# A change to a kernel

A Trainium2 kernel in raw Bass. Each change is traced through the code before it is run; then its result is given, and at the end why.

## The inputs

From the reference program:

~~~python
D_MODEL = 1024
BATCH = 1
SEQ = 512
DEPTH = 2
N_MEM = 256
NORM_EPS = 1e-6
A_HEAD_DIM = 64
A_WIDTH = D_MODEL // 2
A_HEADS = A_WIDTH // A_HEAD_DIM
A_DECAY_LORA = 64
A_ICLR_LORA = 64
A_GATE_LORA = 128
A_COLS = 3 * A_WIDTH + A_DECAY_LORA + A_ICLR_LORA + A_GATE_LORA
A_GN_EPS = 64e-5
B_HEAD_DIM = 64
B_WIDTH = D_MODEL // 2
B_HEADS = B_WIDTH // B_HEAD_DIM
B_COLS = 4 * B_WIDTH
RET_CHUNK = 128
ROPE_BASE = 10000.0
HYB_COLS = A_COLS + B_COLS
C_HEAD_DIM = 64
C_V_DIM = 2 * C_HEAD_DIM
C_HEADS = D_MODEL // C_V_DIM
Q_BLOCK = 128
REL_BUCKETS = 32
REL_MAX_DIST = 128
X_HEADS = 4
X_HEAD_DIM = D_MODEL // X_HEADS
D_FF = 4 * D_MODEL
N_EVEN = (DEPTH + 1) // 2
N_ODD = DEPTH // 2
MEM_LEN = 256
EPS = 1e-6
NEG_INF = -1e30
FORCE_SCORE = 1e4
POOL_WIDTH = D_MODEL // 2
POOL_WINDOWS = (2, 4, 8, 16)
POOL_GROUPS = len(POOL_WINDOWS)
POOL_GROUP_DIM = POOL_WIDTH // POOL_GROUPS
DN_WIDTH = D_MODEL - POOL_WIDTH
DN_HEAD_DIM = 128
DN_HEADS = DN_WIDTH // DN_HEAD_DIM
def setup_inputs(seed=0):
    out = dict(first_inputs(seed))
    for name, value in second_inputs(seed + 1).items():
        if name != "x":
            out[name + "_2"] = value
    return out
def setup_inputs(seed=0):
    import zlib
    import numpy as np
    out = dict(_drawn_inputs(seed))
    spreads = {}
    factors = {'mem_norm_w': 8.0,
     'norm_cross_w': 8.0,
     'rwkv_w2': 5.689,
     'rwkv_ln_w': 6.351,
     'rwkv_ln_b': 4.937,
     'ret_ln_w': 5.169,
     'diff_lq1': 5.17,
     'diff_lq2': 8.0,
     'diff_ln_w': 6.114,
     'a_o_norm_2': 3.269,
     'c_ln_2': 3.265,
     'c_pe_k_2': 8.0,
     'c_pe_v_2': 2.906,
     'xa_ln_2': 8.0,
     'xa_mem_ln_2': 6.455}
    for name, (base, spread) in spreads.items():
        noise = np.random.default_rng([zlib.crc32(name.encode()), seed]).standard_normal(out[name].shape)
        drawn = base * np.exp(spread * noise) if base else spread * noise
        out[name] = jnp.asarray(drawn.astype(out[name].dtype))
    for name, factor in factors.items():
        out[name] = (out[name] * factor).astype(out[name].dtype)
    return out
~~~

## The kernel

This version passes the check below. Parts that the changes do not touch are left out, as marked.

~~~python
from contextlib import ExitStack, contextmanager
from functools import partial
import math
import numpy as np
import concourse.bass as bass
from concourse import mybir
F32 = mybir.dt.float32
F32R = mybir.dt.float32r
ACT = mybir.ActivationFunctionType
ALU = mybir.AluOpType
AX = mybir.AxisListType
P = 128
D = 1024
T = 512
M = 256
KD = D // P
NT = T // P
NM = M // P
FF = 4 * D
# ... lines 20 to 25 left out
SPLIT = 2
# ... lines 27 to 38 left out
    G = FF // 512
# ... lines 40 to 74 left out
        for _, _, _, nk, _, _, padded in blocks:
# ... lines 76 to 84 left out
    out, at = {}, 0
# ... lines 86 to 93 left out
    row, col = (i % CH)[:, None], np.arange(CH)[None, :]
# ... lines 95 to 143 left out
    def __init__(self, sem):
        self.sem, self.total, self.base = sem, 0, 0
    def up(self, n=1, times=1):
        self.total += n * times
        return n
    def at(self, n):
        return self.base + n
class Core:
    def __init__(self, nc, ctx, dram):
        self.nc, self.ctx, self.dram = nc, ctx, dram
        self.signals, self.uses = {}, {}
        self.where, _ = place_blocks(weight_plan())
        self.blocks = [b for stage_blocks in self.where.values() for b in stage_blocks]
        self.vec_at, nvec = vector_plan()
        sb = lambda name, shape, dt=F32: ctx.enter_context(nc.sbuf_tensor(name, shape, dt))
        self.ps = ctx.enter_context(nc.psum_tensor("ps", [P, 8, 512], F32))
        self.hT = sb("hT", [P, KD, T])
        self.raw = [sb(f"w_raw{s}", [P, BW]) for s in range(RAW)]
        self.whi = [sb(f"w_hi{s}", [P, BW], F32R) for s in range(SPLIT)]
        self.wlo = [sb(f"w_lo{s}", [P, BW], F32R) for s in range(SPLIT)]
        self.masks = sb("masks", [P, 3, P])
        self.tri = sb("tri", [P, 10, CH])
        self.vec = sb("vec", [P, nvec])
# ... lines 167 to 170 left out
        self.before = self.tri[:, 0, :]
# ... lines 172 to 180 left out
    def counter(self, name):
        if name not in self.signals:
            self.signals[name] = Signal(self.ctx.enter_context(self.nc.semaphore(name)))
        return self.signals[name]
    def v(self, name, col=0):
# ... lines 186 to 197 stand in the diff
        s.base = s.total
        return s
# ... lines 200 to 204 left out
    def link(self, eng, ins, done):
        ins.then_inc(done.sem, done.up())
        eng.wait_ge(done.sem, done.total)
    def load_block(self, sp, b, source=None, width=None, at=None):
# ... lines 209 to 233 left out
    shape = list(ap.shape)
    return ap.unsqueeze(axis).broadcast_to(shape[:axis] + [n] + shape[axis:])
class Tables:
    def __init__(self, c, signal, *loads):
        self.c, self.loads = c, loads
        self.landed = c.begin(signal)
    def issue(self, sp):
        for dst, name in self.loads:
# ... lines 242 to 244 left out
def linear(c, name, x_hi, x_lo, n_tok, forms, act_evac=None, dve_evac=None, norm=None, side=None, tables=None, beside=None):
    blocks = c.where[name]
    shapes, tile = [], 0
    for (b, _, width), form in zip(blocks, forms):
# ... lines 249 to 253 left out
    for _, _, t0, n in shapes:
# ... lines 255 to 259 left out
        parts = [range(KD * i // n, KD * (i + 1) // n) for i in range(n)]
# ... lines 261 to 266 left out
    late = norm and norm.late
    with c.stage("linear_tile_taken", "linear_tile_scaled") as (block, taken, scaled):
# ... lines 269 to 274 left out
            def _(sp):
                side.load(sp)
            @block.gpsimd
            def _(pool):
                side.lo_parts(pool)
# ... lines 280 to 288 left out
        def _(pe):
            for i, ((b, _, _), (form, w, t0, n)) in enumerate(zip(blocks, shapes)):
# ... lines 291 to 293 left out
                for j in range(n):
# ... lines 295 to 297 left out
                    if form == "T":
                        out = c.ps[:, t % 4, 0:n_tok]
                        pairs = [(whi[:, k, P * j:P * j + P], x_hi[:, k, :], wlo[:, k, P * j:P * j + P], x_lo[:, k, :])
                                 for k in range(KD)]
                    else:
# ... lines 303 to 312 stand in the diff
                        norm.late_products(pe, t)
                if i in pe_side:
# ... lines 315 to 348 left out
        def _(act):
            work(act, c.make_hi, act_evac, act_side, late and (norm.late_roots, norm.late_row), None, beside and beside.act)
        @block.vector
        def _(dve):
            work(dve, c.make_lo, dve_evac, dve_side, late and (norm.late_sums, lambda dve: None), scale, beside and beside.dve)
class InverseRoots:
    def __init__(self, c, sums, dim, eps, col):
        self.c, self.sums, self.dim, self.eps = c, sums, dim, eps
        self.var, self.std, self.r, self.half, self.rstd = (col[:, i, :] for i in range(5))
        self.summed, self.var_ready, self.root_ready, self.step, self.ready = \
            (c.begin(n) for n in ("sum_ready", "var_ready", "root_ready", "root_step", "rstd_ready"))
    def root(self, act):
        act.wait_ge(self.var_ready.sem, self.var_ready.at(1))
        act.activation(self.std, self.var, ACT.Sqrt).then_inc(self.root_ready.sem, self.root_ready.up())
# ... lines 363 to 371 left out
class TokenRoots:
    def __init__(self, c, name, sums, dim, eps, col, turn=0):
        self.c, self.sums, self.dim, self.eps, self.turn = c, sums, dim, eps, turn
        self.var, self.std, self.r, self.half, self.rstd = col
        open_signal = c.counter if turn else c.begin
        self.var_ready, self.root_ready, self.step = (open_signal(f"{name}_{part}") for part in ("var_ready", "root_ready", "root_step"))
    def variance(self, dve):
        dve.tensor_scalar(self.var, self.sums, 1.0 / self.dim, self.eps, ALU.mult, ALU.add).then_inc(self.var_ready.sem, self.var_ready.up())
    def root(self, act):
        act.wait_ge(self.var_ready.sem, self.var_ready.at(self.turn + 1))
        act.activation(self.std, self.var, ACT.Sqrt).then_inc(self.root_ready.sem, self.root_ready.up())
    def refine(self, dve):
        c = self.c
        dve.wait_ge(self.root_ready.sem, self.root_ready.at(self.turn + 1))
        c.link(dve, dve.reciprocal(self.r, self.std), self.step)
# ... lines 387 to 396 stand in the diff
        c = self.c
        self.roots = InverseRoots(c, c.ps[:, 4, 0:self.n_tok // P], D, EPS, self.col)
        self.landed, self.square, self.added, self.spread, self.normed, self.hi_ready, self.lo_pool, self.lo_dve = \
# ... lines 400 to 408 stand in the diff
    def squares(self, tiles, act):
# ... lines 410 to 417 stand in the diff
        for k in tiles[tiles[0] == 0:]:
            dve.wait_ge(self.square.sem, self.square.at(k + 1))
            self.c.link(dve, dve.tensor_tensor(first, first, self.buf[:, k, 0:self.n_tok], ALU.add), self.added)
    def sums(self, pe):
        pe.wait_ge(self.added.sem, self.added.at(KD - 1))
        for p in range(self.n_tok // P):
            mm = pe.matmul(self.c.ps[:, 4, p:p + 1], self.buf[:, 0, P * p:P * p + P], self.c.ones[:, 0:1], start=True, stop=True)
        mm.then_inc(self.roots.summed.sem, self.roots.summed.up())
    def spread_roots(self, pe):
        pe.wait_ge(self.roots.ready.sem, self.roots.ready.at(1))
        for p in range(self.n_tok // P):
            mm = pe.matmul(self.c.ps[:, 5, P * p:P * p + P], self.col[:, 4, p:p + 1].broadcast_to([P, P]), self.c.ident, start=True, stop=True)
        mm.then_inc(self.spread.sem, self.spread.up())
    def lo_part(self, eng, k, done):
        eng.wait_ge(self.hi_ready.sem, self.hi_ready.at(k + 1))
# ... lines 433 to 447 stand in the diff
            self.lo_part(dve, KD - 1, self.lo_dve)
    def hi_parts(self, tiles, act):
        for k in tiles:
            act.wait_ge(self.normed.sem, self.normed.at(k + 1))
            act.activation(self.hi[:, k, :], self.buf[:, k, 0:self.n_tok], ACT.Copy).then_inc(self.hi_ready.sem, self.hi_ready.up())
    def lo_parts(self, pool):
        for k in range(self.POOL):
            self.lo_part(pool, k, self.lo_pool)
# ... lines 456 to 464 left out
    def late_products(self, pe, t):
        if t == 1:
            self.sums(pe)
        elif t == 2:
# ... lines 469 to 528 stand in the diff
    def late_row(self, act):
        act.wait_ge(self.spread.sem, self.spread.at(1))
        act.activation(self.row, self.c.ps[:, 5, 0:self.n_tok], ACT.Copy).then_inc(self.row_ready.sem, self.row_ready.up())
        act.activation(self.row1, self.c.ps[:, 6, 0:self.n_tok], ACT.Copy).then_inc(self.row_ready.sem, self.row_ready.up())
    def late_sums(self, dve):
        for i, buf in enumerate((self.buf2, self.buf)):
# ... lines 535 to 537 left out
        first, second = self.pair
# ... lines 539 to 560 left out
    def normalise_source(self, dve, tiles):
        dve.wait_ge(self.row_ready.sem, self.row_ready.at(2))
        for k in tiles:
            dve.scalar_tensor_tensor(self.src[:, k, :], self.src[:, k, :], self.first_weight(k), self.row1, ALU.mult, ALU.mult) \
               .then_inc(self.normed.sem, self.normed.up())
def add_to_residual(c):
    def evac(dve, t, psum, done):
        dve.tensor_tensor(c.hT[:, t, :], c.hT[:, t, :], psum, ALU.add).then_inc(done.sem, done.up())
    return evac
class Split:
# ... lines 571 to 596 stand in the diff
    tile0 = c.tile_done.total
    ends, tiles = [], 0
    for n in range(4 * G):
        tiles += 2 if n < 2 or (n < 4 * G - 2 and n % 4 >= 2) else 4
# ... lines 601 to 614 stand in the diff
                    for g in (1, 2):
# ... lines 616 to 629 left out
            def _(act):
# ... lines 631 to 652 left out
                norm.late_roots(act)
                c.make_hi(act, b0 + 2, BW)
                norm.late_row(act)
# ... lines 656 to 664 stand in the diff
                    b = b0 + n(1)
                    dve.wait_ge(c.hi_made.sem, at(lambda g: b0 + n(g) + 1))
                    dve.tensor_tensor(c.wlo[b % SPLIT][:, :], c.raw[b % RAW][:, :],
                                      c.whi[b % SPLIT][:, :].bitcast(F32), ALU.subtract).then_inc(c.lo_made.sem, 1)
# ... lines 669 to 697 left out
                c.make_lo(dve, b0 + 1, BW)
                norm.late_sums(dve)
                c.make_lo(dve, b0 + 2, BW)
# ... lines 701 to 709 stand in the diff
                def weights(at, n, k):
                    b = b0 + n(1)
                    pe.wait_ge(c.lo_made.sem, at(lambda g: b0 + n(g) + 1))
                    return [w[b % SPLIT][:, :].rearrange("p (k w) -> p k w", k=k) for w in (c.whi, c.wlo)]
                def hidden(at, n, before):
                    for j in range(2):
                        whi, wlo = weights(at, lambda g: n(g) + j, KD)
                        for i in range(2):
                            t = 2 * j + i
                            if before:
                                pe.wait_ge(relu_ready.sem, at(lambda g: relu_ready.at(4 * g + t + 1)))
# ... lines 721 to 730 stand in the diff
                def back(g, at, n, before):
                    for j in range(2):
                        whi, wlo = weights(at, lambda g: n(g) + j, 4)
# ... lines 734 to 748 left out
                    back(g, at, lambda g: 4 * g + 4, g > 0)
# ... lines 750 to 761 stand in the diff
    with c.memory() as sb2:
        mem_norm = Norm(c, sb2("x_mem", [P, KD, M]), M, mem_weight, m_hi, m_lo, sb2("norm_buf", [P, KD, M]), sb2("norm_col", [P, 5, NM]),
                        source=c.dram[mem_name])
# ... lines 765 to 774 left out
    with c.memory() as sb2:
        linear(c, name + "_kv", m_hi, m_lo, M, ["T"] * 4 + ["N"] * 4, act_evac=kv_evac,
               side=Norm(c, c.hT, T, weight, x_hi, x_lo, sb2("norm_buf", [P, KD, T]), sb2("norm_col", [P, 5, NT])))
    qT = y
# ... lines 779 to 785 stand in the diff
    last = len(units) - 1
# ... lines 787 to 886 left out
def head_norm(c, y, n, heads, dim, eps, buf, center=False, gain=None, gate=None, out=None):
    w = P // heads
    N = n * NT * heads
# ... lines 890 to 892 left out
        col = sb("head_col", [P, 5, N])
        roots = InverseRoots(c, c.ps[:, 0, 0:N], dim, eps, col)
# ... lines 895 to 917 left out
        def _(act):
            for j in range(n):
                if center:
                    act.wait_ge(centered.sem, centered.at(j + 1))
                act.activation(buf[:, j, :], y[:, j, :], ACT.Square).then_inc(square.sem, square.up())
# ... lines 923 to 930 left out
        def _(act):
            roots.root(act)
# ... lines 933 to 947 left out
def diff_mixer(c, cross):
    H, lam_init = 8, 0.8 - 0.6 * math.exp(-0.3)
    with c.memory() as sb:
        o = sb("d_o", [P, H, T])
        gain = sb("d_gain", [P, 1])
        with c.memory() as sb2:
# ... lines 954 to 957 left out
            def evac(act, t, psum, done):
                if t < 8:
                    ins = act.activation(qT[:, t, :], psum, ACT.Copy, scale=HD ** -0.5)
                elif t < 16:
                    ins = act.activation(kT[:, t - 8, :], psum, ACT.Copy)
                else:
                    b, i = divmod(t - 16, NT)
# ... lines 965 to 974 stand in the diff
    FLIPS = 7
    def __init__(self, c, sb, bias, neg_lam, gain, H, lam_init):
# ... lines 977 to 1054 left out
    sums, col = sb("d_sums", [P, NT * H]), sb("d_col", [P, 5, NT * H])
# ... lines 1056 to 1061 left out
        roots = [TokenRoots(c, "delta0", sums[:, b], P, EPS, [col[:, k, b] for k in range(5)], turn=n) for n, b in enumerate(BATCHES)]
# ... lines 1063 to 1218 left out
        def _(pe):
            for p in range(NT):
                for j in range(4):
                    mm = pe.transpose(c.ps[:, p, P * j:P * j + P], src[:, j, P * p:P * p + P], c.ident)
                mm.then_inc(turned.sem, turned.up())
        @block.scalar
        def _(act):
            for p in range(NT):
                act.wait_ge(turned.sem, turned.at(p + 1))
                act.activation(dst[:, p, :], c.ps[:, p, :], ACT.Copy).then_inc(taken.sem, taken.up())
# ... lines 1229 to 1331 left out
    def sp(self, sp, i):
        if i == 0:
            self.head_tables.issue(sp)
# ... lines 1335 to 1366 left out
        elif i in (1, 2):
# ... lines 1368 to 1468 left out
            def _(pe):
                for j in range(4):
                    pe.matmul(c.ps[:, j, :], g2[:, P * j:P * j + P], gd, start=True, stop=True).then_inc(gate_ready.sem, gate_ready.up())
# ... lines 1472 to 1543 left out
        left, right, _, _ = kinds[n // NT]
        if n >= 2:
            pe.wait_ge(masked.sem, masked.at(n - 1))
        for h, j, rows, _ in heads:
# ... lines 1548 to 1554 left out
        dst = kinds[n // NT][3][n % NT].rearrange("p (b i) t -> p b i t", b=2)
# ... lines 1556 to 1678 left out
    def __init__(self, c, tables, q, k, rotary, swap, xi, zeta, other, kz, qx):
        self.c, self.tables, self.q, self.k, self.rotary, self.swap, self.xi, self.zeta = c, tables, q, k, rotary, swap, xi, zeta
        self.other, self.kz, self.qx = other, kz, qx
        self.swapped, self.part, self.rotated, self.turned, self.kz_ready = (c.begin(n) for n in ("swapped", "sin_part", "rotated", "turned", "kz_ready"))
    def sp(self, sp, i):
        pass
    def act(self, act, i):
        pass
# ... lines 1687 to 1730 left out
        buf = sb("norm_buf", [P, KD, T])
# ... lines 1732 to 1749 left out
        state, faded = sb("t_state", [P, NT - 1, 4, P]), sb("t_faded", [P, 4, P])
        weighted = [sb(f"t_weighted{i}", [P, H, P]) for i in range(2)]
        sums, col = sb("t_sums", [P, NT, H]), sb("t_col", [P, NT, 5, H])
# ... lines 1753 to 1805 left out
            def _(pool):
                pool.memset(state[:, :, :, :], 0.0).then_inc(state_set.sem, state_set.up())
# ... lines 1808 to 1867 left out
    def __init__(self, c, y_pool, u, s1, s2, inv, edge, w, norm):
        self.c, self.x, self.u, self.s1, self.s2, self.inv, self.edge, self.w, self.norm = c, y_pool, u, s1, s2, inv, edge, w, norm
        self.tables = Tables(c, "nsa_tables_landed", (inv[:, :, :], "pool_inv"), (w[:, :, :], "pool_w"))
        self.step, self.x_ready, self.done, self.scaled = (c.begin(n) for n in ("step", "x_ready", "y_done", "scaled"))
    def sp(self, sp, i):
        if i == 1:
            self.tables.issue(sp)
# ... lines 1875 to 1880 left out
    def act(self, act, i):
        if i == 6:
            for g in range(4):
                act.wait_ge(self.done.sem, self.done.at(g + 1))
                act.activation(self.x[:, g, :], self.c.ps[:, 4 + g, :], ACT.Copy, scale=self.c.v("a_pool_scale_2", g)).then_inc(self.scaled.sem, self.scaled.up())
# ... lines 1886 to 1893 left out
        for g, (src, dst) in enumerate(((u, s1), (s1, s2), (s2, s1), (s1, s2))):
# ... lines 1895 to 1907 left out
def pool_delta_mixer(c, y):
    H, W = 4, 4
    y_dn = y[:, 4:8, :]
    with c.memory() as sb:
        gate = sb("g_gate", [P, H, T])
        ab = sb("g_ab", [8, T])
# ... lines 1914 to 1928 stand in the diff
                    dve.memset(pad[:, :, 0:W - 1], 0.0).then_inc(edge_set.sem, edge_set.up())
            tap, silu = c.begin("tap_done"), c.begin("silu_done")
            def evac(act, t, psum, done):
# ... lines 1932 to 1946 left out
            def convolve(dve, t, psum, done):
                n = t - 4
                if 0 <= n < 12:
                    dve.wait_ge(done.sem, done.at(t + 1))
                    for j in range(W):
# ... lines 1952 to 1954 left out
                        else:
                            ins = dve.scalar_tensor_tensor(qkv[:, n, :], pad[:, n % RING, j:j + T], w, qkv[:, n, :], ALU.mult, ALU.add)
# ... lines 1957 to 1962 stand in the diff
        with c.memory() as sb2:
# ... lines 1964 to 1987 left out
def delta_prepare(c, sb, ab, q, k, v, d, d_beta, tok_w, tok_v, tok_k, chunk_decay, carry, q_root):
    H, N = 4, T // CH
# ... lines 1990 to 1994 left out
    cols, root_cols = sb("g_cols", [P, 3 * 16 + H * N]), sb("g_roots", [P, 5, 32])
# ... lines 1996 to 1998 left out
    roots = TokenRoots(c, "delta0", c.ps[:, 0, 0:32], 1, EPS, [root_cols[:, n, :] for n in range(5)])
# ... lines 2000 to 2007 left out
        def _(sp):
            sp.dma_start(pick[:, :, :], c.dram["pick_row"]).then_inc(landed.sem, landed.up(16))
            sp.dma_start(ab_consts[:, :], c.dram["delta_consts"]).then_inc(landed.sem, landed.up(16))
            sp.wait_ge(landed.sem, landed.at(32))
# ... lines 2012 to 2117 left out
        def _(pool):
            pool.wait_ge(decay_step.sem, decay_step.at(3))
            pool.tensor_tensor(d[:, :, :], d[:, :, :], bc(c.upto, 1, 4 * H), ALU.mult).then_inc(masked.sem, masked.up())
def delta_chunks(c, sb, work, q, tT, attnT, u0, wT, tok_w, tok_v, tok_k, chunk_decay, carry, q_root, o_buf, gate, y):
    H = 4
# ... lines 2123 to 2147 left out
        def _(dve):
            for p in range(NT):
                dve.wait_ge(u0_done.sem, u0_done.at(p + 1))
                dve.tensor_copy(u0[:, p, :], c.ps[:, p % 2, :]).then_inc(u0_taken.sem, u0_taken.up())
    o = o_buf.rearrange("p h t -> p (h t)").rearrange("p (n v) -> p n v", v=2 * P)
    square, sums, col = sb("g_square", [P, 2, 2, P]), sb("g_sums", [P, 2 * T // CH]), sb("g_o_col", [P, 5, 2 * T // CH])
# ... lines 2154 to 2161 left out
        roots = [TokenRoots(c, f"delta{b}", sums[:, by_run(b)], P, EPS, [col[:, k, by_run(b)] for k in range(5)]) for b in range(2)]
        pairs = [(hh, g) for hh in range(2) for g in range(2)]
        head = lambda hh, g: slice(P * (2 * g + hh), P * (2 * g + hh) + P)
        at = lambda hh: slice(P * hh, P * hh + P)
# ... lines 2166 to 2274 left out
def nsa_mixer(c, cross):
    with c.memory() as sb:
        q = sb("n_q", [P, 8, T])
        with c.memory() as sb2:
# ... lines 2279 to 2290 left out
                def _(dve):
                    dve.memset(kvc[:, NSA_GROUPS, :], 0.0).then_inc(cleared.sem, cleared.up())
            def evac(act, t, psum, done):
# ... lines 2294 to 2306 left out
                else:
                    dst, i = (vs, t - 15) if t < 19 else (vw, t - 21)
                    ins = act.activation(dst[:, i, :], psum[:, 0:256], ACT.Copy)
# ... lines 2310 to 2319 stand in the diff
        output_and_cross(c, sb, "c_out", q, cross)
class Compressed:
    def __init__(self, c, sb, tables, w1, w2, any_key, kvc, q, gates, gates_by_token, ckT, cv, cprobT):
# ... lines 2323 to 2326 left out
        self.row = NSA_HEADS * N_CMP
        self.room = sb("n_cprob", [P, NT * self.row + CH])
# ... lines 2329 to 2336 left out
    def sp(self, sp, i):
        if i == 0:
            self.bias_table.issue(sp)
# ... lines 2340 to 2377 left out
        elif i in (8, 9):
# ... lines 2379 to 2414 left out
        elif i in (8, 9):
# ... lines 2416 to 2452 left out
        elif i in (8, 9):
# ... lines 2454 to 2464 left out
    at = lambda s, m: slice(2 * m + s, 2 * m + s + 1)
# ... lines 2466 to 2590 left out
        Norm(c, c.hT, T, weight, None, None, sb("norm_buf", [P, KD, T]), sb("norm_col", [P, 5, NT])).emit(block)
# ... lines 2592 to 2594 left out
def hybrid(c, mixers, out_name, cross):
    with c.memory() as sb:
        y = sb("hyb_y", [P, KD, T])
        mixers(c, y)
        output_and_cross(c, sb, out_name, y, cross)
def program(nc, dram, stop=99):
    with ExitStack() as ctx:
        c = Core(nc, ctx, dram)
        with c.stage("tables_landed") as (block, landed):
            @block.sync
            def _(sp):
                sp.dma_start(c.hT[:, :, :], dram["x"]).then_inc(landed.sem, landed.up(16))
                sp.dma_start(c.vec[:, :], dram["vectors"]).then_inc(landed.sem, landed.up(16))
                sp.dma_start(c.masks[:, :, :], dram["masks"]).then_inc(landed.sem, landed.up(16))
                sp.dma_start(c.tri[:, :, :], dram["tri"]).then_inc(landed.sem, landed.up(16))
# ... lines 2610 to 2626 stand in the diff
            step()
        with c.stage("out_stored") as (block, stored):
            @block.sync
            def _(sp):
                sp.dma_start(dram["out"], c.hT[:, :, :]).then_inc(stored.sem, stored.up(16))
                sp.wait_ge(stored.sem, stored.at(16))
def pack_weights(inputs):
    parts = []
    for blocks in weight_plan().values():
        for name, layer, row, nk, col, n, padded in blocks:
# ... lines 2637 to 2642 left out
    cols = []
# ... lines 2644 to 2651 left out
    tiles = lambda a: np.ascontiguousarray(a[0].T.reshape(KD, P, -1).transpose(1, 0, 2))
# ... lines 2653 to 2656 left out
    arrays["mem"] = tiles(inputs["mem"])
    arrays["mem_2"] = tiles(inputs["mem_2"])
# ... lines 2659 to 2670 left out
def build(nc, shapes, stop=99):
    dram = {}
    for name, shape in shapes.items():
        dram[name] = nc.dram_tensor(f"in_{name}", shape, F32, kind="ExternalInput").ap()
    dram["bias_rows"] = nc.dram_tensor("bias_rows", (8, T + P), F32, kind="Internal").ap()
    dram["out"] = nc.dram_tensor("out_h", (P, KD, T), F32, kind="ExternalOutput").ap()
# ... lines 2677 to 2686 left out
~~~

## The check

Each version is built for the chip and then run in the instruction-level simulator with its race detector on. The run must end, and the outputs must be finite and agree with the reference within bounds. A version can fail by a data race, a semaphore race, a deadlock, NaN or inf, wrong values, a read of memory that it has not written, or a refusal by the build. The simulator fills memory that was never written with NaN and refuses most reads of bytes that still belong to an earlier tile.

## Change 1, to the kernel above

~~~diff
--- before.py
+++ after.py
@@ -186,12 +186,12 @@
         at = self.vec_at[name][0] + col
         return self.vec[:, at:at + 1]
     @contextmanager
-    def memory(self):
+    def memory(self, side="left"):
         with ExitStack() as ctx:
             def sb(name, shape, dt=F32):
                 self.uses[name] = self.uses.get(name, 0) + 1
                 name = name if self.uses[name] == 1 else f"{name}_{self.uses[name]}"
-                return ctx.enter_context(self.nc.sbuf_tensor(name, shape, dt))
+                return ctx.enter_context(self.nc.sbuf_tensor(name, shape, dt, side=side))
             yield sb
     def begin(self, name):
         s = self.counter(name)
@@ -303,10 +303,12 @@
                         out = c.ps[:, t % 4, 0:w]
                         pairs = [(x_hi[:, k, P * j:P * j + P], whi[:, k, :], x_lo[:, k, P * j:P * j + P], wlo[:, k, :])
                                  for k in range(KD)]
-                    products = [m for a, x, al, xl in pairs for m in ((a, x), (a, xl), (al, x))]
+                    products = [m for a, x, al, xl in pairs for m in ((a, x), (al, x), (a, xl))]
                     for n_m, (a, x) in enumerate(products):
                         if norm and t == 0 and n_m % 3 == 0:
-                            norm.wait_split(pe, n_m // 3)
+                            norm.parts.wait_hi(pe, n_m // 3)
+                        elif norm and t == 0 and n_m % 3 == 2:
+                            norm.parts.wait_lo(pe, n_m // 3)
                         mm = pe.matmul(out, a, x, start=n_m == 0, stop=n_m == len(products) - 1)
                     mm.then_inc(c.tile_done.sem, c.tile_done.up())
                     if late:
@@ -387,10 +389,70 @@
         c.link(dve, dve.scalar_tensor_tensor(self.half, self.r, -0.5, self.r, ALU.mult, ALU.mult), self.step)
         c.link(dve, dve.tensor_tensor(self.half, self.half, self.var, ALU.mult), self.step)
         c.link(dve, dve.scalar_tensor_tensor(self.rstd, self.half, 1.5, self.r, ALU.add, ALU.mult), self.step)
+class Parts:
+    def __init__(self, c, src, weight, hi, lo):
+        self.c, self.src, self.weight, self.hi, self.lo = c, src, weight, hi, lo
+        self.hi_ready, self.lo_ready = c.begin("x_hi_ready"), c.begin("x_lo_ready")
+    def hi_part(self, act, k):
+        scale = self.weight(k) if self.weight else 1.0
+        act.activation(self.hi[:, k, :], self.src[:, k, :], ACT.Copy, scale=scale).then_inc(self.hi_ready.sem, self.hi_ready.up())
+    def lo_part(self, dve, k):
+        hi = self.hi[:, k, :].bitcast(F32)
+        dve.wait_ge(self.hi_ready.sem, self.hi_ready.at(k + 1))
+        if self.weight:
+            ins = dve.scalar_tensor_tensor(self.lo[:, k, :], self.src[:, k, :], self.weight(k), hi, ALU.mult, ALU.subtract)
+        else:
+            ins = dve.tensor_tensor(self.lo[:, k, :], self.src[:, k, :], hi, ALU.subtract)
+        ins.then_inc(self.lo_ready.sem, self.lo_ready.up())
+    def wait_hi(self, pe, k):
+        pe.wait_ge(self.hi_ready.sem, self.hi_ready.at(k + 1))
+    def wait_lo(self, pe, k):
+        pe.wait_ge(self.lo_ready.sem, self.lo_ready.at(k + 1))
+class Ahead(Parts):
+    EARLY = KD - 1
+    def __init__(self, c, weight, pair=None, place=None):
+        if place is None:
+            self.scope = c.memory("right")
+            sb = self.scope.__enter__()
+            self.room = sb("a_x_hi", [P, KD, T], F32R), sb("a_x_lo", [P, KD, T], F32R), sb("a_both", [P, KD])
+        else:
+            self.scope, self.room = place.scope, place.room
+        hi, lo, self.both = self.room
+        self.pair = pair
+        super().__init__(c, c.hT, (lambda k: self.both[:, k:k + 1]) if pair else weight, hi, lo)
+        self.both_ready = c.begin("faded")
+    def close(self):
+        self.scope.__exit__(None, None, None)
+    def combine(self, dve):
+        if self.pair:
+            dve.tensor_tensor(self.both[:, :], *self.pair, ALU.mult).then_inc(self.both_ready.sem, self.both_ready.up())
+    def wait_combined(self, act):
+        if self.pair:
+            act.wait_ge(self.both_ready.sem, self.both_ready.at(1))
+class Added:
+    def __init__(self, c, ahead):
+        self.c, self.ahead = c, ahead
+    def evac(self, dve, t, psum, done):
+        c = self.c
+        if t:
+            self.ahead.lo_part(dve, t - 1)
+        dve.tensor_tensor(c.hT[:, t, :], c.hT[:, t, :], psum, ALU.add).then_inc(done.sem, done.up())
+    def sp(self, sp, i):
+        pass
+    def pe(self, pe, i):
+        pass
+    def dve(self, dve, i):
+        pass
+    def act(self, act, i):
+        added = self.tiles_taken
+        for t in (2 * i, 2 * i + 1):
+            if t < Ahead.EARLY:
+                act.wait_ge(added.sem, added.at(t + 1))
+                self.ahead.hi_part(act, t)
 class Norm:
     POOL = 3
-    def __init__(self, c, src, n_tok, weight, out_hi, out_lo, buf, col, source=None, row=None):
-        self.late, self.row = row is not None, row
+    def __init__(self, c, src, n_tok, weight, out_hi, out_lo, buf, col, source=None, row=None, ahead=None):
+        self.late, self.row, self.ahead = row is not None, row, ahead
         self.c, self.src, self.weight, self.hi, self.lo, self.buf, self.source = c, src, weight, out_hi, out_lo, buf, source
         self.n_tok, self.col = n_tok, col
     def start(self):
@@ -400,9 +462,8 @@
             (c.begin(n) for n in ("source_landed", "square_ready", "square_added", "rstd_spread", "norm_ready", "norm_hi_ready",
                                   "norm_lo_ready_pool", "norm_lo_ready_dve"))
         self.row_ready = c.begin("norm_row_ready")
-    def wait_split(self, pe, k):
-        sem, n = (self.lo_pool, k + 1) if k < self.POOL else (self.lo_dve, k + 1 - self.POOL)
-        pe.wait_ge(sem.sem, sem.at(n))
+        if self.late:
+            self.parts = self.ahead or Parts(c, self.src, self.weight, self.hi, self.lo)
     def load(self, sp):
         if self.source is not None:
             sp.dma_start(self.src[:, :, :], self.source).then_inc(self.landed.sem, self.landed.up(16))
@@ -410,8 +471,6 @@
         if self.source is not None and tiles[0] == 0:
             act.wait_ge(self.landed.sem, self.landed.at(16))
         for k in tiles:
-            if self.late:
-                self.wait_split(act, k)
             act.activation(self.buf[:, k, 0:self.n_tok], self.src[:, k, :], ACT.Square).then_inc(self.square.sem, self.square.up())
     def add_squares(self, tiles, dve):
         first = self.buf[:, 0, 0:self.n_tok]
@@ -433,15 +492,11 @@
         eng.tensor_tensor(self.lo[:, k, :], self.buf[:, k, 0:self.n_tok], self.hi[:, k, :].bitcast(F32), ALU.subtract).then_inc(done.sem, done.up())
     def apply(self, tiles, dve):
         in_place = self.hi is None
-        if not self.late:
-            dve.wait_ge(self.spread.sem, self.spread.at(1))
+        dve.wait_ge(self.spread.sem, self.spread.at(1))
         for k in tiles:
             dst = self.src[:, k, :] if in_place else self.buf[:, k, 0:self.n_tok]
-            if self.late:
-                ins = dve.tensor_scalar(dst, self.src[:, k, :], self.weight(k), None, ALU.mult)
-            else:
-                ins = dve.scalar_tensor_tensor(dst, self.src[:, k, :], self.weight(k), self.c.ps[:, 5, 0:self.n_tok], ALU.mult, ALU.mult)
-            ins.then_inc(self.normed.sem, self.normed.up())
+            dve.scalar_tensor_tensor(dst, self.src[:, k, :], self.weight(k), self.c.ps[:, 5, 0:self.n_tok], ALU.mult, ALU.mult) \
+               .then_inc(self.normed.sem, self.normed.up())
             if not in_place and k - 1 >= self.POOL:
                 self.lo_part(dve, k - 1, self.lo_dve)
         if not in_place and tiles[-1] == KD - 1:
@@ -469,60 +524,62 @@
             self.spread_roots(pe)
     def emit(self, block, first=None):
         self.start()
-        c, in_place = self.c, self.hi is None
+        if self.late:
+            self.emit_parts(block, first)
+        else:
+            self.emit_whole(block)
+    def emit_parts(self, block, first):
+        c, done = self.c, Ahead.EARLY if self.ahead else 0
+        @block.scalar
+        def _(act):
+            for k in range(done, KD):
+                if first and k == 1:
+                    c.make_hi(act, first[0], first[2])
+                self.parts.hi_part(act, k)
+        @block.vector
+        def _(dve):
+            for k in range(done, KD):
+                if first and k == 1:
+                    c.make_lo(dve, first[0], first[2])
+                self.parts.lo_part(dve, k)
+    def emit_whole(self, block):
         @block.sync
         def _(sp):
             self.load(sp)
         @block.scalar
         def _(act):
-            if not self.late:
-                self.squares(range(KD), act)
-                self.roots.root(act)
-            if first:
-                c.make_hi(act, first[0], first[2])
-            if not in_place:
+            self.squares(range(KD), act)
+            self.roots.root(act)
+            if self.hi is not None:
                 self.hi_parts(range(KD), act)
         @block.vector
         def _(dve):
-            if not self.late:
-                self.add_squares(range(KD), dve)
-                self.roots.refine(dve)
+            self.add_squares(range(KD), dve)
+            self.roots.refine(dve)
             self.apply(range(KD), dve)
-        if not self.late:
-            @block.tensor
-            def _(pe):
-                self.sums(pe)
-                self.spread_roots(pe)
-        @block.gpsimd
-        def _(pool):
-            if first:
-                c.make_lo(pool, first[0], first[2])
-            if not in_place:
+        @block.tensor
+        def _(pe):
+            self.sums(pe)
+            self.spread_roots(pe)
+        if self.hi is not None:
+            @block.gpsimd
+            def _(pool):
                 self.lo_parts(pool)
 class DoubleNorm(Norm):
-    def __init__(self, c, n_tok, first_weight, weight, out_hi, out_lo, buf, buf2, col, row, row1):
-        super().__init__(c, c.hT, n_tok, None, out_hi, out_lo, buf, col, row=row)
-        self.first_weight, self.second_weight, self.buf2, self.row1 = first_weight, weight, buf2, row1
+    def __init__(self, c, n_tok, first_weight, ahead, buf, buf2, col, row, row1):
+        super().__init__(c, c.hT, n_tok, None, ahead.hi, ahead.lo, buf, col, row=row, ahead=ahead)
+        self.first_weight, self.buf2, self.row1 = first_weight, buf2, row1
         n = n_tok // P
-        self.both = col[:, 10, 0:KD]
         self.r12, self.ratio = col[:, 11, 0:n], col[:, 12, 0:n]
         self.cols = [[col[:, 5 * m + i, 0:n] for i in range(5)] for m in range(2)]
     def start(self):
         c, n = self.c, self.n_tok // P
         super().start()
-        self.both_ready = c.begin("faded")
         self.pair = [TokenRoots(c, "delta0", c.ps[:, 4, 0:n], D, EPS, self.cols[0]), TokenRoots(c, "delta0", self.ratio, D, EPS, self.cols[1], turn=1)]
-        self.weight = lambda k: self.both[:, k:k + 1]
-    def apply(self, tiles, dve):
-        for k in range(KD):
-            ins = dve.tensor_tensor(self.both[:, k:k + 1], self.first_weight(k), self.second_weight(k), ALU.mult)
-        self.c.link(dve, ins, self.both_ready)
-        super().apply(tiles, dve)
     def late_roots(self, act):
         for k in range(KD):
             act.activation(self.buf2[:, k, :], self.src[:, k, :], ACT.Square, scale=self.first_weight(k)).then_inc(self.square.sem, self.square.up())
         for k in range(KD):
-            self.wait_split(act, k)
             act.activation(self.buf[:, k, 0:self.n_tok], self.src[:, k, :], ACT.Square).then_inc(self.square.sem, self.square.up())
         for roots in self.pair:
             roots.root(act)
@@ -571,26 +628,17 @@
     late = False
     def __init__(self, c, src, hi, lo):
         self.c, self.src, self.hi, self.lo = c, src, hi, lo
-    def wait_split(self, pe, k):
-        pe.wait_ge(self.lo_ready[k % 2].sem, self.lo_ready[k % 2].at(k // 2 + 1))
     def emit(self, block, first=None):
-        hi_ready, *self.lo_ready = (self.c.begin(n) for n in ("split_hi_ready", "split_lo_ready_dve", "split_lo_ready_pool"))
+        self.parts = Parts(self.c, self.src, None, self.hi, self.lo)
         @block.scalar
         def _(act):
             for k in range(KD):
-                act.activation(self.hi[:, k, :], self.src[:, k, :], ACT.Copy).then_inc(hi_ready.sem, hi_ready.up())
-        def lo_parts(eng, odd):
-            for k in range(odd, KD, 2):
-                eng.wait_ge(hi_ready.sem, hi_ready.at(k + 1))
-                eng.tensor_tensor(self.lo[:, k, :], self.src[:, k, :], self.hi[:, k, :].bitcast(F32), ALU.subtract) \
-                   .then_inc(self.lo_ready[odd].sem, self.lo_ready[odd].up())
+                self.parts.hi_part(act, k)
         @block.vector
         def _(dve):
-            lo_parts(dve, 0)
-        @block.gpsimd
-        def _(pool):
-            lo_parts(pool, 1)
-def mlp(c, name, weight):
+            for k in range(KD):
+                self.parts.lo_part(dve, k)
+def mlp(c, name, following=None):
     G = FF // 512
     blocks = c.where[name]
     b0, off0, _ = blocks[0]
@@ -601,14 +649,15 @@
         ends.append(tiles)
     c.tiles_end += [tile0 + n for n in ends]
     with c.memory() as sb:
-        x_hi, x_lo = sb("mlp_x_hi", [P, KD, T], F32R), sb("mlp_x_lo", [P, KD, T], F32R)
-        norm = Norm(c, c.hT, T, weight, x_hi, x_lo, sb("norm_buf", [P, KD, T]), sb("norm_col", [P, 5, NT]), row=sb("norm_row", [P, T])[:, :])
+        x_hi, x_lo = c.ahead.hi, c.ahead.lo
+        norm = Norm(c, c.hT, T, None, x_hi, x_lo, sb("norm_buf", [P, KD, T]), sb("norm_col", [P, 5, NT]), row=sb("norm_row", [P, T])[:, :], ahead=c.ahead)
         relu, u = sb("mlp_relu", [P, 4, T]), sb("mlp_u", [P, 4, T])
         u_hi, u_lo = ([sb(f"mlp_u_{part}{i}", [P, 4, T], F32R) for i in range(2)] for part in ("hi", "lo"))
         stream = c.dram["weights"][off0:off0 + len(blocks) * P * BW].rearrange("(b p w) -> b p w", p=P, w=BW)
         with c.stage("relu_ready", "u_ready", "u_hi_ready", "u_lo_ready", "sum_taken") as \
                 (block, relu_ready, u_ready, u_hi_ready, u_lo_ready, sum_taken):
             norm.emit(block)
+            ahead = Ahead(c, *following, place=c.ahead) if following else None
             def groups(eng, group, counts):
                 group(0, lambda f: f(0))
                 with eng.Fori(0, (G - 2) // 2) as turn:
@@ -656,9 +705,15 @@
                 for t in range(4):
                     u_part(0, first, 0, t)
                 groups(act, group, [(u_ready, 4), (u_hi_ready, 4)])
-                for b in (b0 + 4 * G - 1, b0 + 4 * G):
+                for n, b in enumerate((b0 + 4 * G - 1, b0 + 4 * G)):
                     if b < len(c.blocks):
                         c.make_hi(act, b, c.blocks[b][2])
+                    if ahead:
+                        if n == 0:
+                            ahead.wait_combined(act)
+                        for k in ((0, 1, 2), (3, 4, 5, 6))[n]:
+                            act.wait_ge(sum_taken.sem, sum_taken.at(8 * (G - 1) + k + 1))
+                            ahead.hi_part(act, k)
             @block.vector
             def _(dve):
                 def lo_part(at, n):
@@ -701,9 +756,13 @@
                 dve.wait_ge(norm.row_ready.sem, norm.row_ready.at(1))
                 hidden(0, first, 0, None)
                 groups(dve, group, [(relu_ready, 4), (u_lo_ready, 4), (sum_taken, 8)])
+                if ahead:
+                    ahead.combine(dve)
                 for t in range(8):
                     if t in (0, 4) and b0 + 4 * G - 1 + t // 4 < len(c.blocks):
                         c.make_lo(dve, b0 + 4 * G - 1 + t // 4, c.blocks[b0 + 4 * G - 1 + t // 4][2])
+                    if ahead and t:
+                        ahead.lo_part(dve, t - 1)
                     sum_part(first, t, lambda g: ends[4 * G - 3])
             @block.tensor
             def _(pe):
@@ -721,10 +780,12 @@
                             cols = slice(P * i, P * i + P)
                             for k in range(KD):
                                 if not before and t == 0:
-                                    norm.wait_split(pe, k)
+                                    norm.parts.wait_hi(pe, k)
                                 pe.matmul(c.ps[:, t, :], whi[:, k, cols], x_hi[:, k, :], start=k == 0, stop=False)
-                                pe.matmul(c.ps[:, t, :], whi[:, k, cols], x_lo[:, k, :], start=False, stop=False)
-                                mm = pe.matmul(c.ps[:, t, :], wlo[:, k, cols], x_hi[:, k, :], start=False, stop=k == KD - 1)
+                                pe.matmul(c.ps[:, t, :], wlo[:, k, cols], x_hi[:, k, :], start=False, stop=False)
+                                if not before and t == 0:
+                                    norm.parts.wait_lo(pe, k)
+                                mm = pe.matmul(c.ps[:, t, :], whi[:, k, cols], x_lo[:, k, :], start=False, stop=k == KD - 1)
                             mm.then_inc(c.tile_done.sem, 1)
                             if not before:
                                 norm.late_products(pe, t)
@@ -750,12 +811,16 @@
                 hidden(first, lambda g: 4 * g, False)
                 groups(pe, group, [(c.tile_done, 12)])
                 back(G - 1, lambda f: f(G - 1), lambda g: 4 * g + 2, True)
+    if following:
+        c.ahead = ahead
+    else:
+        c.ahead.close()
 def tile_evac(dst, scale=1.0):
     def evac(act, t, psum, done):
         act.activation(dst[:, t, :], psum[:, 0:dst.shape[2]], ACT.Copy, scale=scale).then_inc(done.sem, done.up())
     return evac
 def output_and_cross(c, sb, out_name, y, cross):
-    l, mem_name, mem_weight, weight = cross
+    l, mem_name, mem_weight, weight, mlp_weight = cross
     name = f"x{l}"
     x_hi, x_lo = sb("x_hi", [P, KD, T], F32R), sb("x_lo", [P, KD, T], F32R)
     m_hi, m_lo = sb("x_m_hi", [P, KD, M], F32R), sb("x_m_lo", [P, KD, M], F32R)
@@ -779,7 +844,9 @@
     linear(c, name + "_q", x_hi, x_lo, T, ["T"] * 4, act_evac=tile_evac(qT, 1 / 16))
     with c.memory() as sb2:
         cross_core(c, sb2, qT, kT, v, x_hi, x_lo)
-    linear(c, name + "_o", x_hi, x_lo, T, ["T"] * 4, dve_evac=add_to_residual(c))
+    c.ahead = Ahead(c, mlp_weight)
+    added = Added(c, c.ahead)
+    linear(c, name + "_o", x_hi, x_lo, T, ["T"] * 4, dve_evac=added.evac, beside=added)
 def cross_core(c, sb, qT, kT, v, o_hi, o_lo):
     Q = T // 2
     units = [(h, slice(Q * i, Q * i + Q)) for h in range(4) for i in range(2)]
@@ -965,10 +1032,11 @@
                     ins = act.activation(v[:, i, 256 * b:256 * b + 256], psum[:, 0:256], ACT.Copy)
                 ins.then_inc(done.sem, done.up())
             with c.memory() as sb3:
-                x_hi, x_lo = sb3("d_x_hi", [P, KD, T], F32R), sb3("d_x_lo", [P, KD, T], F32R)
+                x_hi, x_lo = c.ahead.hi, c.ahead.lo
                 linear(c, "diff", x_hi, x_lo, T, ["T"] * 8 + ["N"] * 4, act_evac=evac,
-                       norm=Norm(c, c.hT, T, lambda k: c.v("norm_mix_w", 8 + k), x_hi, x_lo, o, sb3("norm_col", [P, 5, NT]), row=sb3("norm_row", [P, T])[:, :]),
+                       norm=Norm(c, c.hT, T, None, x_hi, x_lo, o, sb3("norm_col", [P, 5, NT]), row=sb3("norm_row", [P, T])[:, :], ahead=c.ahead),
                        beside=DiffTables(c, sb3, bias, neg_lam, gain, H, lam_init))
+            c.ahead.close()
             diff_core(c, sb2, qT, kT, v, o, bias, neg_lam, gain, H)
         output_and_cross(c, sb, "diff_out", o, cross)
 class DiffTables:
@@ -1914,15 +1982,15 @@
         qkv = sb("g_qkv", [P, 3 * H, T])
         q, k, v = qkv[:, 0:4, :], qkv[:, 4:8, :], qkv[:, 8:12, :]
         with c.memory() as sb2:
-            x_hi, x_lo = sb2("g_x_hi", [P, KD, T], F32R), sb2("g_x_lo", [P, KD, T], F32R)
+            x_hi, x_lo = c.ahead.hi, c.ahead.lo
             RING, PAD = 3, Pooling.PAD
             pad = sb2("g_pad", [P, RING, W - 1 + T])
             u, sums = sb2("p_u", [P, 4, PAD + T]), sb2("p_sums", [P, 2 * 4 * (PAD + T)])
             s1, s2 = (sums[:, 4 * (PAD + T) * n:4 * (PAD + T) * (n + 1)].rearrange("p (g t) -> p g t", g=4) for n in range(2))
             inv, edge, pool_w = sb2("p_inv", [P, 4, PAD]), sb2("p_edge", [P, 4, PAD]), sb2("p_w", [P, 4, P])
             row = sb2("norm_row", [P, 2, T])
-            norm = DoubleNorm(c, T, lambda k: c.v("final_norm_w", k), lambda k: c.v("a_ln_2", k), x_hi, x_lo, y,
-                              sums[:, 0:KD * T].rearrange("p (k t) -> p k t", k=KD), sb2("norm_col", [P, 13, KD]), row[:, 0, :], row[:, 1, :])
+            norm = DoubleNorm(c, T, lambda k: c.v("final_norm_w", k), c.ahead, y,
+                              sums[:, 0:KD * T].rearrange("p (k t) -> p k t", k=KD), sb2("norm_col", [P, 13, NT]), row[:, 0, :], row[:, 1, :])
             with c.stage("edge_set") as (block, edge_set):
                 @block.vector
                 def _(dve):
@@ -1957,6 +2025,7 @@
                         c.link(dve, ins, tap)
             linear(c, "pool_delta", x_hi, x_lo, T, ["T"] * 11, act_evac=evac, dve_evac=convolve, norm=norm,
                    beside=Pooling(c, y[:, 0:4, :], u, s1, s2, inv, edge, pool_w, norm))
+        c.ahead.close()
         d, d_beta = sb("g_decay", [P, 4 * H, CH]), sb("g_decay_beta", [P, 4 * H, CH])
         tok_w, tok_v, tok_k = (sb(n, [P, NT, HALF]) for n in ("g_tok_w", "g_tok_v", "g_tok_k"))
         chunk_decay, carry, q_root = sb("g_chunk_decay", [P, H, T // CH]), sb("g_carry", [P, 2 * T // CH]), sb("g_q_root", [P, 2 * T // CH])
@@ -2310,10 +2379,11 @@
                 ins.then_inc(done.sem, done.up())
             cprobT = w1[:, :, :].rearrange("p (j l) d -> p j (l d)", j=NSA_HEADS // 2)
             with c.memory() as sb3:
-                x_hi, x_lo = sb3("n_x_hi", [P, KD, T], F32R), sb3("n_x_lo", [P, KD, T], F32R)
+                x_hi, x_lo = c.ahead.hi, c.ahead.lo
                 linear(c, "nsa", x_hi, x_lo, T, ["T"] * 8 + ["N"] + ["T"] + ["N"], act_evac=evac, tables=tables,
-                       norm=Norm(c, c.hT, T, lambda k: c.v("c_ln_2", k), x_hi, x_lo, q, sb3("norm_col", [P, 5, NT]), row=sb3("norm_row", [P, T])[:, :]),
+                       norm=Norm(c, c.hT, T, None, x_hi, x_lo, q, sb3("norm_col", [P, 5, NT]), row=sb3("norm_row", [P, T])[:, :], ahead=c.ahead),
                        beside=Compressed(c, sb3, tables, w1, w2, any_key, kvc, q, gates, gates_by_token, ckT, cv, cprobT))
+            c.ahead.close()
             extra = sb2("n_slots", [P, 15, T])
             slots = [kvc[:, n, :] for n in range(5)] + [extra[:, n, :] for n in range(15)]
             nsa_core(c, sb2, q, ks, kw, vs, vw, gates, cprobT, cv, slots, dist, inv_slope)
@@ -2610,17 +2680,20 @@
                 sp.dma_start(c.keep[:, :], dram["chunk_keep"]).then_inc(landed.sem, landed.up(16))
                 c.load_ahead(sp, RAW)
                 sp.wait_ge(landed.sem, landed.at(80))
-        def cross(l, mem_name, mem_weight, mem_at, weight, at):
-            return l, mem_name, lambda k: c.v(mem_weight, mem_at + k), lambda k: c.v(weight, at + k)
+        def cross(l, mem_name, mem_weight, mem_at, weight, at, mlp_weight):
+            return l, mem_name, lambda k: c.v(mem_weight, mem_at + k), lambda k: c.v(weight, at + k), lambda k: c.v(mlp_weight, at + k)
+        def vectors(name):
+            at, n = c.vec_at[name]
+            return c.vec[:, at:at + n]
         steps = [
-            lambda: hybrid(c, rwkv_retention_mixer, "hyb_out", cross(0, "mem", "mem_norm_w", 0, "norm_cross_w", 0)),
-            lambda: mlp(c, "mlp0", lambda k: c.v("norm_mlp_w", k)),
-            lambda: diff_mixer(c, cross(1, "mem", "mem_norm_w", 0, "norm_cross_w", KD)),
-            lambda: mlp(c, "mlp1", lambda k: c.v("norm_mlp_w", KD + k)),
-            lambda: hybrid(c, pool_delta_mixer, "a_out", cross(2, "mem_2", "xa_mem_ln_2", 0, "xa_ln_2", 0)),
-            lambda: mlp(c, "mlp2", lambda k: c.v("ff_ln_2", k)),
-            lambda: nsa_mixer(c, cross(3, "mem_2", "xa_mem_ln_2", KD, "xa_ln_2", KD)),
-            lambda: mlp(c, "mlp3", lambda k: c.v("ff_ln_2", KD + k)),
+            lambda: hybrid(c, rwkv_retention_mixer, "hyb_out", cross(0, "mem", "mem_norm_w", 0, "norm_cross_w", 0, "norm_mlp_w")),
+            lambda: mlp(c, "mlp0", (lambda k: c.v("norm_mix_w", KD + k),)),
+            lambda: diff_mixer(c, cross(1, "mem", "mem_norm_w", 0, "norm_cross_w", KD, "norm_mlp_w")),
+            lambda: mlp(c, "mlp1", (None, (vectors("final_norm_w"), vectors("a_ln_2")))),
+            lambda: hybrid(c, pool_delta_mixer, "a_out", cross(2, "mem_2", "xa_mem_ln_2", 0, "xa_ln_2", 0, "ff_ln_2")),
+            lambda: mlp(c, "mlp2", (lambda k: c.v("c_ln_2", k),)),
+            lambda: nsa_mixer(c, cross(3, "mem_2", "xa_mem_ln_2", KD, "xa_ln_2", KD, "ff_ln_2")),
+            lambda: mlp(c, "mlp3"),
             lambda: norm_in_place(c, lambda k: c.v("final_ln_2", k)),
         ]
         for step in steps[stop] if isinstance(stop, slice) else steps[:stop]:
~~~

### Trace

1. Hunks in order.
- `memory` gains `side`, passed to `nc.sbuf_tensor`.
- `linear`: product order becomes (hi,hi), (lo,hi), (hi,lo); waits become `norm.parts.wait_hi` / `wait_lo`.
- New `Parts` (signals `x_hi_ready`, `x_lo_ready`), `Ahead` (right-side `a_x_hi`, `a_x_lo`, `a_both`, signal `faded`), `Added` (an evacuation and a `beside`).
- `Norm`: `ahead`, `parts`, `emit_parts`, `emit_whole`; `wait_split` goes. `DoubleNorm` loses `apply`; its column buffer shrinks to NT wide. `Split` uses `Parts`, with no gpsimd share.
- `mlp`: takes its split from `c.ahead`, builds a second `Ahead` in the same room, and adds hi and lo parts and a combine in its last group.
- `output_and_cross`: opens an `Ahead` before the `_o` linear.
- The diff, pool_delta and nsa mixers read `c.ahead`, then close it. `program` passes the weights.

2. `linear` order. With `products = ... ((a, x), (al, x), (a, xl))`, which products need lo? For form "T", `x` is `x_hi` and `xl` is `x_lo`, so only index 2 of each triple reads `x_lo`. For form "N", `a` is `x_hi` and `al` is `x_lo`, so index 1 would read lo, ahead of the wait at `n_m % 3 == 2`. The wait exists only for `t == 0`, and every linear printed in the diff with a `norm` starts with "T". That closes for the printed calls; later tiles follow the tile-0 waits on the same in-order PE queue.

3. `Added` in the `_o` linear. `Ahead` calls `c.begin("x_hi_ready")`, so base = total; call it B. For t = 0 DVE adds into `hT[:,0]`. Act then does `act.wait_ge(added.sem, added.at(1))` and `hi_part(0)`, which makes hi B+1. For t = 1 DVE first runs `lo_part(0)`, waiting for `hi_ready.at(1)` = B+1, then adds tile 1. At t = 7 it runs `lo_part(6)`, waiting for B+7, which act supplies after tile 6 is taken; tile 7 is then added. Act stops at t = 6 because of `t < Ahead.EARLY`, with EARLY = 7. So hi and lo both end with seven increments, total B+7. No cycle arises within these lines. Where `work` places `beside.act` against `make_hi`, and who sets `tiles_taken`, is left out.

4. Operands. `hi_part` is an ACT copy with a `[P,1]` scale; `lo_part` is `scalar_tensor_tensor` in SBUF with a `[P,1]` scalar. All tensors start at partition 0, so the different-quadrant rule for two SBUF inputs does not arise. Part 7's source `hT[:,7]` was written by DVE in the previous stage; the stage code that orders stages is left out.

5. `Norm` in `mlp0`. `norm.emit(block)` calls `start()`, which sets `self.parts = self.ahead or Parts(...)`; `ahead=c.ahead`, so `parts` is the `Ahead` made in `output_and_cross`, with no new `begin`. `emit_parts` has `done` = 7 and loops `range(7, 8)`: act runs `hi_part(7)`, and DVE runs `lo_part(7)` waiting for `hi_ready.at(8)`. With base B that is B+8, which `hi_part(7)` supplies. After both, the totals are B+8 for hi and, with its own base, L+8 for lo. So far consistent.

6. The next printed line in `mlp` is `ahead = Ahead(c, *following, place=c.ahead) if following else None`. For mlp0 `following` is a one-tuple, so it is truthy. Its constructor reaches `Parts.__init__`, which does `self.hi_ready, self.lo_ready = c.begin("x_hi_ready"), c.begin("x_lo_ready")`. Does this make a separate counter? `begin` does `s = self.counter(name)`, then `s.base = s.total`, `return s`; `counter` returns `self.signals[name]` whenever the name exists. So the new `Ahead` and `norm.parts` hold the very same two `Signal` objects, and the old one's base has just moved. After the emission of step 5 the base goes from B to B+8, and for lo from L to L+8.

7. Does any later code still use the old base through `norm.parts`? The PE closure, which is defined after that line, runs `norm.parts.wait_hi(pe, k)` in `hidden(first, ..., False)` for t = 0. `wait_hi` computes `self.hi_ready.at(k + 1)`, and `at` returns `self.base + n`, evaluated at the call. For k = 0 it waits for B+9, where B+1 was meant. The semaphore holds B+8 once `hi_part(7)` is done.

8. Who raises it to B+9? The only further increments in this stage are `ahead.hi_part(act, k)` at the end of act's block. For k = 0 they come after `act.wait_ge(sum_taken.sem, sum_taken.at(8 * (G - 1) + k + 1))`. G = FF // 512 = 8, so that is the 57th `sum_taken`, raised by DVE's `sum_part` for the last group's first tile. Act is in any case still in `groups(act, ...)`, which needs hidden results from PE. PE sits at its first hidden matmul, so no `sum_taken` ever arrives. PE waits for act, act waits for PE and DVE: a cycle with no other incrementer.

9. Does the moment at which closures run rescue it? If `@block` functions are traced at decoration, step 7 stands. If they were deferred to the end of the block, the base would be B+7 when `Ahead` is built. `lo_part(7)` would then wait for B+15 on a semaphore that `hi_part(7)` brings to B+8, with later raises again behind `sum_taken`; DVE stalls and PE's `wait_lo` with it. Either reading leaves the wait unmet.

10. The remaining places. `combine` writes `both` before act's `wait_combined`, ordered by `faded`. In the last group the new hi overwrites `x_hi` only after the back tiles of group G−1, which follow the last hidden matmuls in PE's in-order completion. `mlp3` has no `following`, so its base stays. The diff, pool_delta and nsa linears show no second `begin` between `start` and their waits. The SBUF total cannot be formed from the printed lines; the mixers' and the MLP's hi/lo pairs move rather than grow, while the 32 KiB pair is new only beside the `_o` linear.

11. Weighing. Steps 2 to 4 leave the first step of the program without a visible fault. The rebased shared signals of steps 6 to 8 are certain on every schedule: `mlp0`'s PE waits for `x_hi_ready` to reach the value that only the following layer's parts produce, and those stand behind PE's own work. A wrong-value or race outcome is not reached, because no matmul of `mlp0` starts. The forecast is a deadlock in `mlp0`, with some doubt left for the unseen parts of the builder's allocation.

Verdict before the run: it deadlocks (chance of passing: 4 in 100).

### Result

The version deadlocked.

~~~text
DeadlockException: Deadlock detected!
simulate(): machine quiescent with 42 timeline(s) still parked — deadlock:
  core 0 I-27507: parked on SemWait { wait: SyncWait { sync_type: semaphore, id: 105, ant_name: Some("weights_lo_made"), wait_mode: sem_ge_reg, wait_value: None, wait_reg: Some("SP_tmp_6666") }, receive_overhead_ns: 0 }
  core 0 I-6714: parked on SemWait { wait: SyncWait { sync_type: semaphore, id: 127, ant_name: Some("var_ready"), wait_mode: sem_ge_imm, wait_value: Some(6), wait_reg: None }, receive_overhead_ns: 8 }
  core 0 I-6954: parked on SemWait { wait: SyncWait { sync_type: semaphore, id: 126, ant_name: Some("sum_ready"), wait_mode: sem_ge_imm, wait_value: Some(10), wait_reg: None }, receive_overhead_ns: 7 }
  core 0 I-7255: parked on SemWait { wait: SyncWait { sync_type: semaphore, id: 140, ant_name: Some("x_hi_ready"), wait_mode: sem_ge_imm, wait_value: Some(33), wait_reg: None }, receive_overhead_ns: 29 }
[cut]
~~~

## Trying a fix

Steps 6 to 8 found it. Thread I-7255 is parked on `x_hi_ready` for 33, which fits `norm.parts.wait_hi(pe, 0)` if the rebased count is 32. The waits on `sum_ready` and `var_ready` likely follow from it. Each `Parts` must keep its own base; separate counters would also do.

~~~diff
--- before.py
+++ after.py
@@ -394,4 +394,5 @@
         self.c, self.src, self.weight, self.hi, self.lo = c, src, weight, hi, lo
         self.hi_ready, self.lo_ready = c.begin("x_hi_ready"), c.begin("x_lo_ready")
+        self.hi_base, self.lo_base = self.hi_ready.base, self.lo_ready.base
     def hi_part(self, act, k):
         scale = self.weight(k) if self.weight else 1.0
@@ -399,5 +400,5 @@
     def lo_part(self, dve, k):
         hi = self.hi[:, k, :].bitcast(F32)
-        dve.wait_ge(self.hi_ready.sem, self.hi_ready.at(k + 1))
+        dve.wait_ge(self.hi_ready.sem, self.hi_base + k + 1)
         if self.weight:
             ins = dve.scalar_tensor_tensor(self.lo[:, k, :], self.src[:, k, :], self.weight(k), hi, ALU.mult, ALU.subtract)
@@ -406,7 +407,7 @@
         ins.then_inc(self.lo_ready.sem, self.lo_ready.up())
     def wait_hi(self, pe, k):
-        pe.wait_ge(self.hi_ready.sem, self.hi_ready.at(k + 1))
+        pe.wait_ge(self.hi_ready.sem, self.hi_base + k + 1)
     def wait_lo(self, pe, k):
-        pe.wait_ge(self.lo_ready.sem, self.lo_ready.at(k + 1))
+        pe.wait_ge(self.lo_ready.sem, self.lo_base + k + 1)
 class Ahead(Parts):
     EARLY = KD - 1
~~~

The old `Ahead` keeps B, so `mlp0` waits for B+1 to B+8, all supplied before its tail. The new one keeps B+8, and its seven early parts plus one late part reach B+16. No tensor or semaphore is added, and the build already went through. The remaining risk is a fault further on that the deadlock hid, in the tail of `mlp`, in `DoubleNorm` or in a mixer's unprinted scheduling. Chance of passing: 77 in 100.

The patched version passed the check.

The run confirms the cause: with each `Parts` holding the base it opened with, the check passes; the patched version was not run on a chip. The patch cures the fault, adds no order, and keeps the early split and the shared room; nothing of the change is given up. It works because each base is read before a later `begin` of that name moves it, and because the new `Ahead` is built after the earlier one's last parts are emitted. No other printed place shows the slip. The try's link to the `sum_ready` and `var_ready` waits leans on left-out lines and is marked likely.

## Why change 1 failed

The rule comes from the code: `begin` returns the stored `Signal` for a name and rebases it, so an object that computes its waits later reads the newest base.

Before the change, `mlp` made one `Norm`, whose `start` opened its counters once, and no second `begin` of those names came before PE's `wait_split`.

A chip would hang as well: the semaphore arithmetic settles it, and the Trainium skill's page "Debugging Trainium Hangs" lists unsatisfiable waits as a cause.

The trace in hindsight. The forecast was right, by the right cause. Steps 6 to 8 decided it.

Step 8 has one false statement: "Act is in any case still in `groups(act, ...)`". The printed order puts `norm.late_roots(act)` before `groups`; the body of `Norm.late_roots` is left out, but the parked waits on `var_ready` and `sum_ready` fit act stopping there for want of PE's `sums`. The cycle holds all the same.

Step 9 hedged on when the closures run. The awaited 33 fits the immediate reading, with a base of 32 plus 1. Under the deferred reading DVE would wait for B+15, and 33 would then need a B of 18, which is no multiple of the eight parts of a full split.

Step 3 on `work` and step 4 on stage ordering rest on left-out lines. The space doubt of step 10 was settled when the failing version reached the simulator, and the patched version allocates the same tensors.

To carry over. When a second object, of the same class or not, is built while an earlier one still emits waits, check whether both open a counter of the same name, and recompute each later wait of the earlier object from the moved base.
